# A change to a kernel

A Trainium2 kernel in Tile. Each change is traced through the code before it is run; then its result is given, and at the end why.

## The inputs

From the reference program:

~~~python
D_MODEL = 1024
BATCH = 1
SEQ = 1024
DEPTH = 2
GRID_W = 64
CTX_LEN = 256
N_HEADS_A = 4
DH_A = 64
DV_A = 2 * DH_A
WIDTH_A = N_HEADS_A * DV_A
N_HEADS_B = 4
DK_B = 64
DV_B = 64
WIDTH_BK = N_HEADS_B * DK_B
WIDTH_B = N_HEADS_B * DV_B
FN_GROUPS = 4
FN_GROUP_DIM = 64
WIDTH_C = FN_GROUPS * FN_GROUP_DIM
MIX_WIDTH = WIDTH_A + WIDTH_B + WIDTH_C
PROJ_SIZES = (WIDTH_A, WIDTH_A, WIDTH_A, WIDTH_BK, WIDTH_BK, WIDTH_BK, WIDTH_B, WIDTH_B, WIDTH_C)
PROJ_WIDTH = 3 * WIDTH_A + 3 * WIDTH_BK + 2 * WIDTH_B + WIDTH_C
D_FF = 2816
CONV_W = 3
Q_BLOCK = 128
CHUNK = 64
ROPE_BASE = 10000.0
EPS = 1e-6
kernel_name = 'hybrid_diffattn_hgrn2_fnet_convffn_dit'
_drawn_inputs = setup_inputs
def setup_inputs(seed: int = 0) -> dict:
    key = jax.random.key(seed)
    ks = jax.random.split(key, 20)
    f32 = jnp.float32
    def nrm(k, shape, s):
        return s * jax.random.normal(k, shape, f32)
    return {
        'x': nrm(ks[0], (BATCH, SEQ, D_MODEL), 1.0),
        'c': nrm(ks[1], (BATCH, D_MODEL), 1.0),
        'ctx': nrm(ks[2], (BATCH, CTX_LEN, D_MODEL), 1.0),
        'c_ctx': nrm(ks[3], (D_MODEL,), 1.0),
        'w_ada': nrm(ks[4], (DEPTH, D_MODEL, 6 * D_MODEL), 0.5 * D_MODEL ** -0.5),
        'b_ada': nrm(ks[5], (DEPTH, 6 * D_MODEL), 0.02),
        'norm1_w': 1.0 + nrm(ks[6], (DEPTH, D_MODEL), 0.05),
        'norm2_w': 1.0 + nrm(ks[7], (DEPTH, D_MODEL), 0.05),
        'w_in': nrm(ks[8], (DEPTH, D_MODEL, PROJ_WIDTH), D_MODEL ** -0.5),
        'lam_qk': nrm(ks[9], (DEPTH, 4, DH_A), 0.1),
        'subln_w': 1.0 + nrm(ks[10], (DEPTH, DV_A), 0.05),
        'lb_param': nrm(ks[11], (DEPTH, 2, WIDTH_BK), 0.5),
        'hgrn_norm_w': 1.0 + nrm(ks[12], (DEPTH, DV_B), 0.05),
        'w_fnet': nrm(ks[13], (DEPTH, WIDTH_C, WIDTH_C), WIDTH_C ** -0.5),
        'w_out': nrm(ks[14], (DEPTH, MIX_WIDTH, D_MODEL), MIX_WIDTH ** -0.5),
        'w_up': nrm(ks[15], (DEPTH, D_MODEL, 2 * D_FF), D_MODEL ** -0.5),
        'conv_w': jnp.array([0.0, 1.0, 0.0], f32)[None, :, None] + nrm(ks[16], (DEPTH, CONV_W, 2 * D_FF), 0.2),
        'conv_b': nrm(ks[17], (DEPTH, 2 * D_FF), 0.02),
        'w_down': nrm(ks[18], (DEPTH, D_FF, D_MODEL), D_FF ** -0.5),
        'final_norm_w': 1.0 + nrm(ks[19], (D_MODEL,), 0.05),
    }
def setup_inputs(seed=0):
    import zlib
    import numpy as np
    out = dict(_drawn_inputs(seed))
    spreads = {}
    factors = {'norm1_w': 2.907,
     'lam_qk': 8.0,
     'subln_w': 4.249,
     'hgrn_norm_w': 8.0,
     'conv_b': 6.539,
     'norm2_w': 4.65}
    for name, (base, spread) in spreads.items():
        noise = np.random.default_rng([zlib.crc32(name.encode()), seed]).standard_normal(out[name].shape)
        drawn = base * np.exp(spread * noise) if base else spread * noise
        out[name] = __import__('jax').numpy.asarray(drawn.astype(out[name].dtype))
    for name, factor in factors.items():
        out[name] = (out[name] * factor).astype(out[name].dtype)
    return out
~~~

## The kernel

This version passes the check below. Parts that the changes do not touch are left out, as marked.

~~~python
import math
from contextlib import ExitStack
import concourse.bass as bass
import concourse.tile as tile
from concourse import mybir
from concourse._compat import with_exitstack
F32 = mybir.dt.float32
BF16 = mybir.dt.bfloat16
F32R = mybir.dt.float32r
AF = mybir.ActivationFunctionType
ALU = mybir.AluOpType
AX = mybir.AxisListType
PSUM = bass.MemoryType.PSUM
P = 128
D = 1024
KD = D // P
CTX = 256
LAT = 1024
T = CTX + LAT
DEPTH = 2
NH = 4
# ... lines 22 to 24 left out
SG = 256
# ... lines 26 to 28 left out
DFF = 2816
NF = DFF // P
EPS = 1e-6
LAT_CH = [(256, 512), (768, 512)]
CTX_CH = [(0, 256)]
# ... lines 34 to 49 left out
W_TILES = [*range(8), *range(12, 18), *range(20, 24)]
WT = {n: i for i, n in enumerate(W_TILES)}
# ... lines 52 to 57 left out
def backbone(ctx: ExitStack, tc: tile.TileContext, xt, cvec, wada, wada0, win, winv, wout, wup, wdown, wfn,
             small, lam4, cst, rope, dft, chm, out, dbg=None):
    nc = tc.nc
    V, S, G, PE, DMA = nc.vector, nc.scalar, nc.gpsimd, nc.tensor, nc.sync
    cp = ctx.enter_context(tc.tile_pool(name="const", bufs=1))
    wp = ctx.enter_context(tc.tile_pool(name="w", bufs=3))
    dp = ctx.enter_context(tc.tile_pool(name="dram", bufs=1, space=bass.MemoryType.DRAM))
    cs = cp.tile([P, NCST], F32, name="cs")
    sm = cp.tile([P, NSM], F32, name="sm")
    DMA.dma_start(out=sm, in_=small)
    DMA.dma_start(out=cs, in_=cst)
# ... lines 69 to 77 left out
    pj = [dp.tile([NH, 2, P, T], F32, name=f"pj{l}") for l in range(DEPTH)]
    gd = [dp.tile([2, P, T], F32, name=f"gd{l}") for l in range(DEPTH)]
    ud = [dp.tile([2, P, T], F32, name=f"ud{l}") for l in range(DEPTH)]
# ... lines 81 to 95 left out
    def load_w(src, n=1024):
        raw = wp.tile([P, 1024], F32, tag="wr", bufs=2, name="wr")
        DMA.dma_start(out=raw[:, :n], in_=src)
        hi = wp.tile([P, 1024], F32R, tag="wh", name="wh")
        S.copy(out=hi[:, :n], in_=raw[:, :n])
        lo = wp.tile([P, 1024], F32R, tag="wl", bufs=2, name="wl")
        G.tensor_tensor(out=lo[:, :n], in0=raw[:, :n], in1=hi[:, :n], op=ALU.subtract)
# ... lines 103 to 109 left out
    def ada_tiles(fp, l, s, tiles, cb, eng_of, junks):
        for n in tiles:
            raw = fp.tile([P, D], F32, tag="adaw", bufs=3, name="adaw")
            DMA.dma_start(out=raw, in_=wada[l, n])
            for si in s:
                acc = mod[l][si][:, n:n + 1]
                if eng_of() is V:
                    V.scalar_tensor_tensor(out=junks[0], in0=raw, scalar=1.0, in1=cb[si], op0=ALU.mult, op1=ALU.mult, accum_out=acc)
                else:
                    G.tensor_tensor(out=junks[1], in0=raw, in1=cb[si], op=ALU.mult)
                    S.activation(out=junks[1], in_=junks[1], func=AF.Copy, accum_out=acc)
    silus = []
    def ada_start(pool, psp, wpools):
        cb = []
        for s in range(2):
            t = pool.tile([P, D], F32, tag=f"cb{s}", bufs=1, name="cb")
# ... lines 126 to 136 left out
        ws, raws = [], []
# ... lines 138 to 148 left out
        for i in range(4):
            n0 = i * 2
# ... lines 151 to 169 left out
            o = SM["b_ada", 0] + n0
            for s in range(2):
                V.tensor_tensor(out=mod[0][s][:, n0:n0 + 2], in0=tp[:, :, s], in1=sm[:, o:o + 2], op=ALU.add)
                mod_bias(0, s, 8 + n0, 10 + n0)
                mod_scale(0, s, 0, n0, n0 + 2)
        yield
    def ada_quarters(pool, l, s, tiles, cqs, raws):
        part = pool.tile([P, len(s), 4, len(tiles)], F32, tag=f"part{len(s)}{len(tiles)}", bufs=1, name="part")
        for q in range(4):
            for si in s:
                DMA.dma_start(out=cqs[si], in_=csd[si, q * 256:(q + 1) * 256].partition_broadcast(P))
            for i, n in enumerate(tiles):
                raw = raws[i % len(raws)]
                DMA.dma_start(out=raw, in_=wada[l, n, :, q * 256:(q + 1) * 256])
                after = yield
                for si in s:
                    junk = pool.tile([P, 256], BF16, tag="adaj", bufs=1, name="adaj")
                    with tc.issue_after(after):
                        V.scalar_tensor_tensor(out=junk, in0=raw, scalar=1.0, in1=cqs[si], op0=ALU.mult, op1=ALU.mult,
                                               accum_out=part[:, si, q, i:i + 1])
        n0, n1 = tiles[0], tiles[-1] + 1
        for si in s:
            m = mod[l][si][:, n0:n1]
            V.tensor_tensor(out=m, in0=part[:, si, 0], in1=part[:, si, 1], op=ALU.add)
# ... lines 194 to 216 stand in the diff
                V.tensor_tensor(out=m, in0=m, in1=part[:, si, q], op=ALU.add)
            mod_bias(l, si, n0, n1)
    def load_c(places):
        for s, t in enumerate(places):
            DMA.dma_start(out=t, in_=csd[s].partition_broadcast(P))
        return places
    def mod_bias(l, s, n0, n1):
        o = SM["b_ada", l]
        V.tensor_tensor(out=mod[l][s][:, n0:n1], in0=mod[l][s][:, n0:n1], in1=sm[:, o + n0:o + n1], op=ALU.add)
    def mod_scale(l, s, which, k0=0, k1=KD):
        o = SM["n1" if which == 0 else "n2", l]
        part = 1 if which == 0 else 4
        V.scalar_tensor_tensor(out=scl[l][s][:, which * 8 + k0:which * 8 + k1], in0=mod[l][s][:, part * 8 + k0:part * 8 + k1],
                               scalar=1.0, in1=sm[:, o + k0:o + k1], op0=ALU.add, op1=ALU.mult)
    def ranges(with_ctx):
        return [(256, 1024, 0)] + ([(0, 256, 1)] if with_ctx else [])
    class Rstd:
        def __init__(self, acc, tmp):
            self.acc, self.tmp, self.seen, self.more = acc, tmp, set(), {}
        def add(self, x, t0, n, eng=None):
            r = slice(t0, t0 + n)
            if t0 in self.seen:
                sq = self.tmp(n)
                S.activation(out=sq[:, :n], in_=x[:, r], func=AF.Square)
                if eng is PE:
                    self.more.setdefault(t0, []).append(sq)
                    return
                (eng or V).tensor_tensor(out=self.acc[:, r], in0=self.acc[:, r], in1=sq[:, :n], op=ALU.add)
# ... lines 245 to 254 left out
    def four(name, side):
        es = ExitStack()
        return es, [es.enter_context(tc.tile_pool(name=f"{name}{i}", bufs=1, side=side)) for i in range(4)]
    def htiles(hps):
        return [tuple(hps[k // 2].tile([P, T], F32R, tag=f"{t}{k}", name=t) for t in ("hh", "hl")) for k in range(KD)]
    def modulated(xs, rs, l, which, chunks, tmp, hs, ks=range(KD), even=0):
# ... lines 261 to 275 left out
    def spill(ep, dst):
        def f(ps, t0, n):
            st = ep.tile([P, 512], F32, tag="st", name="st")
            S.copy(out=st[:, :n], in_=ps)
            DMA.dma_start(out=dst[:, t0:t0 + n], in_=st[:, :n])
        return f
# ... lines 282 to 286 left out
    def opening(l, hs, ep, pops, ws, steps):
        nts = OPEN
        acc, done = {}, {}
        for ks, chunks in steps:
            for t0, n in chunks:
                for k in ks:
                    for (nt, isq), w in zip(nts, ws):
                        if isq and l == DEPTH - 1 and t0 < CTX:
                            continue
                        key = nt, t0
                        if key not in acc:
                            acc[key], done[key] = pops[t0 >= CTX].tile([P, 512], F32, tag="o", name="o"), 0
                        for a, b in terms3([(w, k * P, hs[k])]):
                            PE.matmul(acc[key][:, :n], lhsT=a, rhs=b[:, t0:t0 + n], start=(done[key] == 0), stop=(done[key] == 3 * KD - 1))
                            done[key] += 1
                for nt, isq in nts:
                    if done.get((nt, t0)) == 3 * KD:
                        spill(ep, pj[l][0, isq])(acc[nt, t0][:, :n], t0, n)
    def mixers(l, hs, hpool, epool, ep, hside, oside):
        last = l == DEPTH - 1
        both = LAT_CH + CTX_CH
        qch = LAT_CH if last else both
        with tc.tile_pool(name=f"psx{l}", bufs=3, space=PSUM) as psx, tc.tile_pool(name=f"psg{l}", bufs=3, space=PSUM) as psg:
            def gemm(nt, chunks, evac):
                w = load_w(win[l, nt])
                for t0, n in chunks:
                    ps = psg.tile([P, 512], F32, tag="g", name="g")
                    for i, (a, b) in enumerate(terms3([(w, k * P, hs[k]) for k in range(KD)])):
                        PE.matmul(ps[:, :n], lhsT=a, rhs=b[:, t0:t0 + n], start=(i == 0), stop=(i == 3 * KD - 1))
                    evac(ps[:, :n], t0, n)
            def gemm_v(j):
                ws = [load_w(winv[l, j, i]) for i in range(2)]
                terms = []
                for i, w in enumerate(ws):
                    for k in range(4):
                        for wi, hi in ((0, 0), (0, 1), (1, 0)):
                            terms.append((wi, hs[i * 4 + k][hi], w[wi][:, k * 256:(k + 1) * 256]))
                terms.sort(key=lambda x: x[0])
                for i in range(0, T // P, 2):
                    ps = psg.tile([P, 2, 256], F32, tag="g", name="gv")
                    for z in range(2):
                        for m, (_, a, b) in enumerate(terms):
                            PE.matmul(ps[:, z, :], lhsT=a[:, (i + z) * P:(i + z + 1) * P], rhs=b, start=(m == 0), stop=(m == len(terms) - 1))
                    st = ep.tile([P, 2, 256], F32, tag="st", name="st")
                    S.copy(out=st, in_=ps)
                    DMA.dma_start(out=vd[l][j, i * P:(i + 2) * P, :].rearrange("(g p) v -> p g v", p=P), in_=st)
            def head(h):
                gemm(4 + h, both, spill(ep, pj[l][h, 0]))
                gemm(h, qch, spill(ep, pj[l][h, 1]))
# ... lines 336 to 342 stand in the diff
                    for i in range(2):
                        gemm(WT[22 + i], qch, spill(ep, ud[l][i]))
                    mark("hgrn1")
                    hgrn_pair(l, 1, gp, psx, gemm, gemm_v, both, qch, ada)
                    mark("fill1")
                    gemm_v(0)
                    head(2)
                zpools = [tc.tile_pool(name=f"za{l}", bufs=1, side=oside)]
                zps = [zpools[0].__enter__()]
                rpool = tc.tile_pool(name=f"rope{l}", bufs=1, side=oside)
                rps = [rpool.__enter__()]
                zls = {}
                def ztiles(i):
# ... lines 356 to 360 left out
                def late(h):
# ... lines 362 to 365 left out
                    W, nb = (512, 2)
                    for isq in range(2):
                        for t0, n in ([] if isq and last else CTX_CH) + [(CTX + a, W) for a in range(0, LAT, W)]:
                            cs_ = slice(t0, t0 + n)
                            raw = rpp.tile([P, W], F32, tag="raw", bufs=nb, name="raw")
                            DMA.dma_start(out=raw[:, :n], in_=pj[l][h, isq, :, cs_])
                            lw = rpp.tile([P, W], F32R, tag="lw", bufs=nb, name="lw")
                            if t0 >= CTX:
                                rot = lw.bitcast(F32)
                                for b in range(4):
                                    DMA.dma_start(out=rot[b * 32:b * 32 + 32, :], in_=pj[l][h, isq, (b ^ 1) * 32:(b ^ 1) * 32 + 32, cs_])
                                for a in range(0, W, 512):
                                    r = slice(a, a + 512)
                                    rp = rpp.tile([P, 2, 512], F32, tag="rp", name="rp")
                                    DMA.dma_start(out=rp, in_=rope[isq, :, :, t0 - CTX + a:t0 - CTX + a + 512])
# ... lines 381 to 395 left out
                with tc.tile_pool(name=f"fnet{l}", bufs=1, side=oside) as fp:
# ... lines 397 to 412 left out
        with tc.tile_pool(name=f"att{l}", bufs=2, side=hside) as ap, tc.tile_pool(name=f"psa{l}", bufs=2, space=PSUM) as pst, \
                tc.tile_pool(name=f"psb{l}", bufs=2, space=PSUM) as ptt, \
                tc.tile_pool(name=f"ropes{l}", bufs=1, side=hside) as rp:
# ... lines 416 to 426 left out
        G.tensor_scalar(out=mp[:, 0, :n], in0=x[:, :n], scalar1=1.0, scalar2=None, op0=ALU.mult)
        G.tensor_tensor(out=mp[:, 1, :n], in0=x[:, :n], in1=mp[:, 0, :n], op=ALU.subtract)
        DMA.dma_start(out=mgd[l][k, :, :, t0:t0 + n].rearrange("i p t -> p i t"), in_=mp[:, :, :n].bitcast(F32))
# ... lines 430 to 432 left out
        V.scalar_tensor_tensor(out=mp[:, 1, :n], in0=ps[:, :n], scalar=scale, in1=mp[:, 0, :n], op0=ALU.mult, op1=ALU.subtract)
        DMA.dma_start(out=mgd[l][k, :, :, t0:t0 + n].rearrange("i p t -> p i t"), in_=mp[:, :, :n].bitcast(F32))
# ... lines 435 to 438 left out
    def wout_all(l, xs, ms, psp, pcp, xsrc, norm, ada, over, before_last):
        last = l == DEPTH - 1
        lo = 256 if last else 0
        late = None
        for ds in [[0, 1]] + [[d] for d in range(2, KD - 2)] + [[KD - 2, KD - 1]]:
# ... lines 444 to 453 left out
            for t0, n in ctx_ + LAT_CH if end else LAT_CH + ctx_:
                r = slice(t0, t0 + n)
                for d, w in zip(ds, ws):
                    ps = psp.tile([P, 512], F32, tag="s", name="gl") if t0 else pcp.tile([P, 256], F32, tag="gc", bufs=2, name="gc")
                    for i, (a, b) in enumerate(terms3([(w, k * P, m) for k, m in ms[:-1]]) + terms3([(w, k * P, m) for k, m in ms[-1:]])):
                        with tc.issue_after(over.ins):
                            PE.matmul(ps[:, :n], lhsT=a, rhs=b[:, r], start=(i == 0), stop=(i == 3 * KD - 1))
                    V.scalar_tensor_tensor(out=xs[d][:, r], in0=ps[:, :n], scalar=modcol(l, 0 if t0 else 1, 2, d), in1=xs[d][:, r],
                                           op0=ALU.mult, op1=ALU.add)
                    DMA.dma_start(out=xmd[l][d, :, r], in_=xs[d][:, r])
                    if late:
                        norm.finish(psp.tile([P, 512], F32, tag="s", name="ss"), *late)
                        yield late
                        late = None
                    norm.add(xs[d], t0, n)
                if end:
                    late = (t0, n)
            for _ in ds[:-1] or ds:
                next(ada, None)
        norm.finish(psp.tile([P, 512], F32, tag="s", name="ss"), *late)
        yield late
    def logsig(gp, ps, n, want_m):
        w = gp.tile([P, 512], F32, tag="w", bufs=2, name="w")
        S.activation(out=w[:, :n], in_=ps, func=AF.Abs)
        S.activation(out=w[:, :n], in_=w[:, :n], func=AF.Exp, scale=-1.0)
        S.activation(out=w[:, :n], in_=w[:, :n], func=AF.Ln, bias=one_t)
        g = gp.tile([P, 512], F32, tag="g", bufs=2, name="g")
        V.scalar_tensor_tensor(out=g[:, :n], in0=ps, scalar=0.0, in1=w[:, :n], op0=ALU.min, op1=ALU.subtract)
        if want_m:
            V.scalar_tensor_tensor(out=w[:, :n], in0=ps, scalar=0.0, in1=w[:, :n], op0=ALU.max, op1=ALU.add)
        return g, w
    def hgrn_pair(l, p, gp, psx, gemm, gemm_v, both, qch, ada):
        last = l == DEPTH - 1
        NCK = T // CH
        kk = gp.tile([P, 2, T], F32, tag="kk", name="kk")
        uw = gp.tile([P, 2, T], F32, tag="uw", name="uw")
        tb = gp.tile([P, 2, NCK], F32, tag="tb", name="tb")
        q = gp.tile([P, T], F32, tag="q", name="q")
        vt = gp.tile([P, T // P, P], F32, tag="vt", name="vt")
        ds = gp.tile([P, 2, NCK, CH], F32, tag="ds", name="ds")
        def zev(d):
            def f(ps, t0, n):
                g, m = logsig(gp, ps, n, True)
                if last:
# ... lines 498 to 511 left out
                if d == 1:
                    V.tensor_tensor(out=uw[:, 1, t0:t0 + n], in0=uw[:, 1, t0:t0 + n], in1=g[:, :n], op=ALU.subtract)
# ... lines 514 to 516 left out
        def gev(ps, t0, n):
            g, _ = logsig(gp, ps, n, False)
# ... lines 519 to 532 left out
            kt = gp.tile([P, 2, SG], F32, tag="A", bufs=2, name="kt")
# ... lines 534 to 562 left out
        for i in range(1, NCK - 1):
            for d in range(2):
                c, c1 = orders[d][i], orders[d][i - 1]
                V.scalar_tensor_tensor(out=ds[:, d, c, :], in0=ds[:, d, c1, :], scalar=dec[:, d, c:c + 1], in1=ds[:, d, c, :],
                                       op0=ALU.mult, op1=ALU.add)
        before = [{orders[d][i]: orders[d][i - 1] for i in range(1, NCK)} for d in range(2)]
        for t0, n in segs(qch):
            g0, ng, c0, nk = t0 // P, n // P, t0 // CH, n // CH
            e2 = gp.tile([P, 2, SG], F32, tag="A", bufs=2, name="e2")
# ... lines 572 to 580 left out
            for lev in range(NLEV):
                A = gp.tile([P, SG], F32, tag=f"LA{lev}", bufs=1, name="LA")
                if lev < NLEV - 1:
# ... lines 584 to 586 left out
                    E = gp.tile([P, 2, SG], F32, tag="E", bufs=2, name="E")
# ... lines 588 to 620 left out
            for g in range(ng):
                for j in range(2):
                    a0 = (2 * g + j) * CH
                    c = c0 + 2 * g + j
                    for i in range(2):
                        for h in range(2):
                            todo = [d for d in range(2) if c in before[d]]
                            if i < len(todo):
                                d, r = todo[i], halves[h]
                                PE.matmul(ops[h][r, a0:a0 + CH], lhsT=ds[r, d, before[d][c], :], rhs=qp[r, d, a0:a0 + CH],
# ... lines 631 to 641 left out
            sq = gp.tile([P, SG], F32, tag="sq", bufs=1, name="sq")
            S.activation(out=sq[:, :n], in_=o[:, :n], func=AF.Square)
            ss = psx.tile([P, 512], F32, tag="x", name="ss")
            PE.matmul(ss[:, :n], lhsT=bdiag, rhs=sq[:, :n], start=True, stop=True)
            S.activation(out=sq[:, :n], in_=ss[:, :n], func=AF.Ln, scale=1.0 / 64, bias=eps_t)
            S.activation(out=sq[:, :n], in_=sq[:, :n], func=AF.Exp, scale=-0.5)
            hw = SM["hg", l]
            gt = gp.tile([P, SG], F32, tag="gt", bufs=1, name="gt")
            DMA.dma_start(out=gt[:, :n], in_=gd[l][p, :, t0:t0 + n])
            V.scalar_tensor_tensor(out=o[:, :n], in0=o[:, :n], scalar=sm[:, hw:hw + 1], in1=gt[:, :n], op0=ALU.mult, op1=ALU.mult)
            V.tensor_tensor(out=o[:, :n], in0=o[:, :n], in1=sq[:, :n], op=ALU.mult)
            merge_out(l, 4 + p, t0, n, o, gp, SG)
            for _ in range(2):
                next(ada, None)
    def fnet(l, fp, psx, with_ctx):
        wf = fp.tile([P, 2, 256], F32, name="wf")
        DMA.dma_start(out=wf, in_=wfn[l])
        cm = fp.tile([P, 2, 2, P], F32, name="cm")
        DMA.dma_start(out=cm, in_=chm)
        for t0, L, s in ranges(with_ctx):
            H, Q = L // 2, L // 4
# ... lines 663 to 671 left out
            for i in range(2):
                u = fp.tile([P, L], F32, tag=f"u{s}", name="u")
                DMA.dma_start(out=u[:, :L], in_=ud[l][i, :, t0:t0 + L])
# ... lines 675 to 679 left out
                V.tensor_tensor(out=uo[:, 1:H], in0=f, in1=b, op=ALU.subtract)
                V.memset(uo[:, 0:H + 1:H], 0.0)
                fa = fp.tile([P, 4, Q], F32, tag=f"fa{s}", name="fa")
                for a, (t, op) in enumerate(((ue, ALU.add), (ue, ALU.subtract), (uo, ALU.subtract), (uo, ALU.add))):
# ... lines 684 to 691 left out
                u2 = fp.tile([P, 3], F32, tag="u2", bufs=2, name="u2")
# ... lines 693 to 725 left out
    def attention(l, ap, zs, more, pst, ptt):
        last = l == DEPTH - 1
# ... lines 728 to 793 left out
        def turn_(i, b):
            w = keep[i]
            if b == 0:
                w["at"] = ap.tile([P, 10, P], F32, tag="at", name="at")
# ... lines 798 to 804 left out
        def product(i):
            h, qs = work[i]
            w, hd = keep[i], heads[h]
            m, a = len(qs), qs[0]
            op = ptt.tile([P, 2, P], F32, tag="t", name="op")
            nb = w["nk"] // P
            for k in range(m):
                for j in range(nb):
                    heads["mm"] = PE.matmul(op[:, k, :], lhsT=w["at"][:, k * nb + j, :], rhs=hd["vt"][:, j, :], start=(j == 0), stop=(j == nb - 1))
            V.tensor_copy(out=hd["oh"][:, a:a + m, :], in_=op[:, :m, :])
            for qt in qs:
                jk = ap.tile([P, P], F32, tag="jk", name="jk")
                S.activation(out=jk, in_=hd["oh"][:, qt, :], func=AF.Square, accum_out=hd["st"][:, 2, qt:qt + 1])
# ... lines 818 to 854 left out
    class Blocks:
        def __init__(self, l, xs, rs, hs, db):
            self.l, self.xs, self.rs, self.hs, self.db = l, xs, rs, hs, db
            self.B11 = [tuple(h[:, H0] for h in hs[k]) for k in range(4)]
            self.B21 = [tuple(h[:, H0] for h in hs[4 + k]) for k in range(4)]
            self.B22 = [tuple(h[:, H1] for h in hs[4 + k]) for k in range(4)]
# ... lines 861 to 873 left out
        def add(self, chunk):
            t0, n = chunk
            l, xs, r = self.l, self.xs, slice(t0, t0 + n)
# ... lines 877 to 906 left out
            for k in range(4):
                if k % 2:
                    V.tensor_tensor(out=b21[k], in0=b21[k], in1=b11[k], op=ALU.subtract)
                else:
                    V.scalar_tensor_tensor(out=b21[k], in0=b21[k], scalar=b2[k], in1=b11[k], op0=ALU.add, op1=ALU.subtract)
                self.parts(b22[k], b2[k], *self.B22[k])
        def split(self, eng, x, to):
            S.copy(out=to[0], in_=x)
            eng.tensor_tensor(out=to[1], in0=x, in1=to[0], op=ALU.subtract)
        def fourth(self, pool):
            self.T4 = [tuple(pool.tile([P, 512], F32R, tag=f"t4{k}{i}", name="t4") for i in range(2)) for k in range(4)]
            for k in range(4):
                self.split(G, self.xs[4 + k][:, H0], self.T4[k])
    def prep_act(l, hs, raw, f, late=None):
        last = l == DEPTH - 1
        DMA.dma_start(out=raw[:, 256 if last else 0:], in_=actd[l][f, :, 256 if last else 0:])
        ah, al = hs[f % KD]
        def some(r):
            S.copy(out=ah[:, r], in_=raw[:, r])
            G.tensor_tensor(out=al[:, r], in0=raw[:, r], in1=ah[:, r], op=ALU.subtract)
        if late is None:
            some(slice(256 if last else 0, T))
        else:
            some(slice(256, T))
            if not last:
                late.append(lambda: some(slice(0, 256)))
        return ah, al
    def phase_up(l, blocks, psp, pcp, fp, nrm, q, p1, cvs, rest):
        last = l == DEPTH - 1
# ... lines 936 to 942 stand in the diff
        def fill(after, n):
            for _ in range(n):
                try:
# ... lines 946 to 956 stand in the diff
        def product(ps, w, c, ops, first):
            todo = [(w[i], k, ops[k][j]) for i, k, j in [(0, k, j) for k in range(4) for j in range(2)] + [(1, k, 0) for k in range(4)]]
            for i, (a, k, b) in enumerate(todo):
                PE.matmul(ps, lhsT=a[:, c + k * P:c + (k + 1) * P], rhs=b, start=(first and i == 0), stop=(i == len(todo) - 1), skip_group_check=True)
        def context(w):
            if last:
                return None
            ps = pcp.tile([P, 256], F32, tag="gc", bufs=2, name="gc")
            for h in range(2):
                product(ps, w, h * 512, [tuple(x[:, 0:256] for x in hs[h * 4 + k]) for k in range(4)], h == 0)
# ... lines 967 to 992 stand in the diff
            w = split(q)
            j.B = bank("pB")
            def p6():
                product(j.E, w, 0, blocks.T2, False)
                S.copy(out=u1[:, q2], in_=j.E)
            def p5():
                product(j.B, w, 512, blocks.T1, True)
                S.copy(out=u2[:, q2], in_=j.B)
            for x in (p5, p6) if j.f == 0 else (p6, p5):
                x()
# ... lines 1003 to 1009 stand in the diff
            w = split(j.r2, q2 if last and j.f else slice(0, 1024))
            if j.f == 0:
                j.D = bank("pD")
                for h, ops in enumerate((blocks.B11, blocks.B21)):
                    product(j.D, w, h * 512, ops, h == 0)
                S.copy(out=u2[:, q1], in_=j.D)
            j.c2 = context(w)
            if j.f:
                product(j.E, w, 512, blocks.T4, False)
                S.copy(out=u2[:, q1], in_=j.E)
# ... lines 1020 to 1023 left out
        def conv(nt, u, c):
            cv = nextcv()
            tap = [sm[:, cw + nt * 3 + j:cw + nt * 3 + j + 1] for j in range(3)]
            for src, t0, n in ([] if last else [(c, 0, 256)]) + [(u, 256, 1024)]:
                S.activation(out=cv[:, t0:t0 + n], in_=src, func=AF.Identity, scale=tap[1], bias=sm[:, cb + nt:cb + nt + 1])
                V.scalar_tensor_tensor(out=cv[:, t0 + 1:t0 + n], in0=src[:, 0:n - 1], scalar=tap[0], in1=cv[:, t0 + 1:t0 + n], op0=ALU.mult, op1=ALU.add)
                done = V.scalar_tensor_tensor(out=cv[:, t0:t0 + n - 1], in0=src[:, 1:n], scalar=tap[2], in1=cv[:, t0:t0 + n - 1], op0=ALU.mult, op1=ALU.add)
# ... lines 1031 to 1059 stand in the diff
            if f == NF - 1:
# ... lines 1061 to 1070 stand in the diff
        lo = 256 if last else 0
        def fill(after, n):
            for _ in range(n):
                try:
                    rest.send(after.ins)
                except StopIteration:
                    pass
        def down(fs):
            ws = [(load_w(wdown[l, f]), a) for f, a in fs]
            for d in range(KD):
                terms = terms3([(w, d * P, act) for w, act in ws])
                for t0, n in LAT_CH + ([] if last else CTX_CH):
                    r = slice(t0, t0 + n)
                    ps = psp.tile([P, 512], F32, tag="s", name="gl") if t0 else pcp.tile([P, 256], F32, tag="gc", bufs=2, name="gc")
                    for j, (a, b) in enumerate(terms):
# ... lines 1086 to 1092 stand in the diff
            chunks = LAT_CH[:1] + [(768, 256), (1024, 256)] if last else LAT_CH + CTX_CH
            for ci, (t0, n) in enumerate(chunks):
                r = slice(t0, t0 + n)
                step = 4 if ci == 0 else 1
                for d0 in range(0, KD, step):
                    dd = range(d0, min(KD, d0 + step))
# ... lines 1099 to 1103 left out
                    for d in dd:
                        V.scalar_tensor_tensor(out=xs[d][:, r], in0=pss[d], scalar=modcol(l, 0 if t0 else 1, 5, d), in1=xs[d][:, r],
                                               op0=ALU.mult, op1=ALU.add)
                        norm.add(xs[d], t0, n, G if ci < 2 and d % 2 == 0 else PE if t0 == 1024 and d > 3 else V)
                        if before and d == (3 if n == 512 else 6):
                            norm.finish(psp.tile([P, 512], F32, tag="s", name="ss"), *before)
                before = (t0, n)
            return before
        for d in range(KD):
            DMA.dma_start(out=xs[d][:, lo:], in_=xmd[l][d, :, lo:])
        def prep(f):
            return f, prep_act(l, hs, cvs[f % len(cvs)], f)
        todo = list(enumerate(acts)) + [prep(f) for f in (2, 3)]
        for f in range(0, NF - 2, 2):
            down(todo[:2])
            todo = todo[2:]
            todo += [prep(f_) for f_ in range(f + 4, min(f + 6, NF))]
        for _ in rest:
# ... lines 1122 to 1125 left out
    def eng():
        turn[0] += 1
        return G if turn[0] % 3 == 1 else V
    xpool = tc.tile_pool(name="x0", bufs=1, side="right")
    xp = xpool.__enter__()
    xs = [xp.tile([P, T], F32, tag=f"x{k}", name="xs") for k in range(KD)]
    prepool = tc.tile_pool(name="pre0", bufs=1, side="right")
    pre = prepool.__enter__()
    n1 = tc.tile_pool(name="n1", bufs=1, side="right")
# ... lines 1135 to 1166 left out
    epool = tc.tile_pool(name="stage0", bufs=2, side="left")
    ep = epool.__enter__()
    def steps0():
        there = {LAT_CH[0]: 0}
        for k in range(0, KD, 2):
            late = {2: LAT_CH[1], 4: CTX_CH[0]}.get(k)
# ... lines 1173 to 1184 left out
    if True:
        lq = ntmp().rearrange("p (l i d) -> p l i d", l=DEPTH, d=DH)
        DMA.dma_start(out=lq, in_=lam4)
        lt = ntmp()[:, :256].rearrange("p (l i d) -> p l i d", l=DEPTH, d=DH)
        V.tensor_tensor(out=lt, in0=lq[:, :, 0:4:2, :], in1=lq[:, :, 1:4:2, :], op=ALU.mult)
        ls = pre.tile([P, DEPTH, 2], F32, tag="ls", name="ls")
        V.tensor_reduce(out=ls, in_=lt, axis=AX.X, op=ALU.add)
# ... lines 1192 to 1195 left out
        for l in range(DEPTH):
            li = 0.8 - 0.6 * math.exp(-0.3 * l)
            V.tensor_tensor(out=nlam[:, l:l + 1], in0=ls[:, l, 1:2], in1=ls[:, l, 0:1], op=ALU.subtract)
# ... lines 1199 to 1202 left out
        V.tensor_tensor(out=lw[:, 0, :], in0=x0, in1=x1, op=ALU.max)
        V.tensor_tensor(out=lw[:, 1, :], in0=x0, in1=lw[:, 0, :], op=ALU.subtract)
        V.tensor_tensor(out=lw[:, 2, :], in0=x1, in1=lw[:, 0, :], op=ALU.subtract)
# ... lines 1206 to 1210 left out
        V.tensor_tensor(out=lx[:, 0, :], in0=lx[:, 1, :], in1=lx[:, 2, :], op=ALU.add)
        S.activation(out=lx[:, 0, :], in_=lx[:, 0, :], func=AF.Ln)
        V.tensor_tensor(out=lbt[:, 0, :], in0=lw[:, 2, :], in1=lx[:, 0, :], op=ALU.subtract)
        V.tensor_tensor(out=lbt[:, 1, :], in0=lw[:, 1, :], in1=lx[:, 0, :], op=ALU.subtract)
# ... lines 1215 to 1230 stand in the diff
        cqs = [pool.tile([P, 256], F32, tag=f"cq{i}", name="cq") for i in range(2)]
        raws = [pool.tile([P, 256], F32, tag=f"adaq{i}", name="adaq") for i in range(2)]
        yield from ada_quarters(pool, 0, (0, 1), range(40, 48), cqs, raws)
# ... lines 1234 to 1241 stand in the diff
        last = l == DEPTH - 1
        src = [xt[k] for k in range(KD)] if l == 0 else [xsd[k] for k in range(KD)]
        hside, oside = ("left", "right")[::1 - 2 * (l % 2)]
        ms, mpools, over = mixers(l, hs, hpool, epool, ep, hside, oside)
        held = []
        def pool(name, side, bufs=1):
            held.append(tc.tile_pool(name=f"{name}{l}", bufs=bufs, side=side))
            return held[-1].__enter__()
        def close():
            held.pop().__exit__(None, None, None)
        nrm = pool("nrm", hside)
        base = len(held)
        pspool = tc.tile_pool(name=f"psbc{l}", bufs=8 if last else 6, space=PSUM)
        psp = pspool.__enter__()
        pcpool = tc.tile_pool(name=f"psc{l}", bufs=2, space=PSUM)
        pcp = pcpool.__enter__() if not last else None
        acc = nrm.tile([P, T], F32, name="acc")
        q = nrm.tile([P, 1024], F32, name="q")
        p1 = nrm.tile([P, 512], F32, name="p1")
# ... lines 1261 to 1264 left out
                return squares[n][-1]
            return Rstd(acc, tmp)
        norm = norm_of()
        hs = [m for _, m in ms]
# ... lines 1269 to 1278 stand in the diff
            blocks.room(place.__enter__())
        mark("wout")
        for chunk in wout_all(l, xs, ms, psp, pcp, src, norm, ada, over, before_last):
            mark(f"norm2_{l}")
            blocks.add(chunk)
            mark("wout")
        xa.__exit__(None, None, None)
        fourth = tc.tile_pool(name=f"t4{l}", bufs=1, side=hside)
        blocks.fourth(fourth.__enter__())
# ... lines 1288 to 1290 left out
        mark(f"ffn_{l}")
        cvs = [fp.tile([P, T], F32, name=f"cv{i}") for i in range(2)] + [acc]
        rest = none(None) if last else ada_rest(fp)
        acts = phase_up(l, blocks, psp, pcp, fp, nrm, q, p1, cvs, rest)
# ... lines 1295 to 1301 stand in the diff
            p_.__exit__(None, None, None)
        tp_ = pool("tmp", hside)
        def ftmp():
            return tp_.tile([P, T], F32, tag="t", bufs=3, name="t")
        if not last:
# ... lines 1307 to 1309 left out
            for k in range(KD):
                DMA.dma_start(out=xsd[k][:, CTX:], in_=xs[k][:, CTX:])
            hpool, hps = four(f"h{l + 1}", oside)
            hs = htiles(hps)
            epool = tc.tile_pool(name=f"stage{l + 1}", bufs=2, side=oside)
            ep = epool.__enter__()
            modulated(xs, rs, l + 1, 0, LAT_CH, ftmp, hs)
            pspool, pops, ps0 = open_psum(l + 1)
            def steps():
                mark("open1")
                yield range(KD), LAT_CH[:1]
                norm.finish(ps0.tile([P, 512], F32, tag="a", bufs=2, name="ss"), *late)
                mark("norm1_1")
                modulated(xs, rs, l + 1, 0, [late], ftmp, hs)
                mark("open1")
                yield range(KD), LAT_CH[1:]
                yield range(KD), [late]
            opening(l + 1, hs, ep, pops, [load_w(win[l + 1, nt]) for nt, _ in OPEN], steps())
# ... lines 1328 to 1374 left out
    for si, L in enumerate((LAT, CTX)):
# ... lines 1376 to 1383 left out
    for si, L in enumerate((LAT, CTX)):
# ... lines 1385 to 1387 left out
def _layout(np, i):
    A = np.ascontiguousarray
# ... lines 1390 to 1444 left out
~~~

## The check

Each version is built for the chip and then run in the instruction-level simulator with its race detector on. The run must end, and the outputs must be finite and agree with the reference within bounds. A version can fail by a data race, a semaphore race, a deadlock, NaN or inf, wrong values, a read of memory that it has not written, or a refusal by the build. The simulator fills memory that was never written with NaN and refuses most reads of bytes that still belong to an earlier tile. Tile gives a tile its slot at its first write; tiles of one tag take their slots in the order in which the code first writes them, while other ready work may be reordered; a deadlock over slots is found when the kernel is built.

## Change 1, to the kernel above

~~~diff
--- before.py
+++ after.py
@@ -194,23 +194,23 @@
             for q in (2, 3):
                 V.tensor_tensor(out=m, in0=m, in1=part[:, si, q], op=ALU.add)
             mod_bias(l, si, n0, n1)
-    def ada_halves(pool, l, tiles):
+    def ada_halves(pool, l, conds, tiles):
         part = pool.tile([P, 2, 4, len(tiles)], F32, tag="part", name="part")
         for q in range(4):
             cb = pool.tile([P, 2, 256], F32, tag="kts", bufs=2, name="cq")
-            for si in range(2):
+            for si in conds:
                 DMA.dma_start(out=cb[:, si, :], in_=csd[si, q * 256:(q + 1) * 256].partition_broadcast(P))
             for i in range(0, len(tiles), 2):
                 raw = pool.tile([P, 2, 256], F32, tag="kts", bufs=2, name="adaq")
                 DMA.dma_start(out=raw, in_=wada[l, tiles[i]:tiles[i] + 2, :, q * 256:(q + 1) * 256].rearrange("i p k -> p i k"))
                 for j in range(2):
-                    for si in range(2):
+                    for si in conds:
                         junk = pool.tile([P, NLEV, CH], F32, tag="mk", bufs=2, name="adaj")[:, 0:4, :]
                         V.scalar_tensor_tensor(out=junk.rearrange("p l t -> p (l t)"), in0=raw[:, j, :], scalar=1.0, in1=cb[:, si, :], op0=ALU.mult, op1=ALU.mult,
                                                accum_out=part[:, si, q, i + j:i + j + 1])
                 yield
         n0, n1 = tiles[0], tiles[-1] + 1
-        for si in range(2):
+        for si in conds:
             m = mod[l][si][:, n0:n1]
             V.tensor_tensor(out=m, in0=part[:, si, 0], in1=part[:, si, 1], op=ALU.add)
             for q in (2, 3):
@@ -336,7 +336,7 @@
             if True:
                 with tc.tile_pool(name=f"hgrn{l}", bufs=1, side=oside) as gp:
                     mark("hgrn0")
-                    ada = ada_halves(gp, 0, range(16, 24)) if l == 0 else none(gp)
+                    ada = ada_halves(gp, l, (0, 1) if l == 0 else (0,), range(16, 24))
                     hgrn_pair(l, 0, gp, psx, gemm, gemm_v, both, qch, ada)
                     mark("fill0")
                     head(1)
@@ -936,7 +936,6 @@
         lo = 256 if last else 0
         cw, cb = SM["cw", l], SM["cb", l]
         hs = blocks.hs
-        W = V if last else G
         next(rest, None)
         u1, u2 = (fp.tile([P, 1024], F32, name=t) for t in ("u1", "u2"))
         q1, q2 = slice(0, 512), slice(512, 1024)
@@ -946,11 +945,13 @@
                     rest.send(after.ins)
                 except StopIteration:
                     pass
+        turn_w = [0]
         def split(x, r=slice(0, 1024)):
+            turn_w[0] += 1
             h = wp.tile([P, 1024], F32R, tag="wh", name="wh")
-            w = wp.tile([P, 1024], F32R, tag="wl", bufs=2, name="wl")
+            w = nrm.tile([P, 1024], F32R, tag="wl2", bufs=1, name="wl") if turn_w[0] % 3 == 0 else wp.tile([P, 1024], F32R, tag="wl", bufs=2, name="wl")
             S.copy(out=h[:, r], in_=x[:, r])
-            G.tensor_tensor(out=w[:, r], in0=x[:, r], in1=h[:, r], op=ALU.subtract)
+            V.tensor_tensor(out=w[:, r], in0=x[:, r], in1=h[:, r], op=ALU.subtract)
             return h, w
         def bank(name):
             return psp.tile([P, 512], F32, tag="s", name=name)
@@ -967,26 +968,29 @@
             return ps
         class Job:
             pass
+        def load(j):
+            j.r2 = nrm.tile([P, 1024], F32, tag="wr2", bufs=2 if last else 1, name="wr2")
+            DMA.dma_start(out=j.r2, in_=wup[l, NF + j.f])
         def begin(f):
             j = Job()
             j.f = f
             j.r1 = wp.tile([P, 1024], F32, tag="wr", bufs=2, name="wr")
-            j.r2 = nrm.tile([P, 1024], F32, tag="wr2", bufs=2, name="wr2")
             DMA.dma_start(out=j.r1, in_=wup[l, f])
-            DMA.dma_start(out=j.r2, in_=wup[l, NF + f])
-            w = split(j.r1)
-            j.E, j.A = bank("pE"), bank("pA")
-            product(j.E, w, 0, blocks.B11, True)
+            j.w1 = split(j.r1)
+            j.E = bank("pE")
+            product(j.E, j.w1, 0, blocks.B11, True)
             S.copy(out=p1, in_=j.E)
-            product(j.A, w, 512, blocks.B21, True)
-            j.c1 = context(w)
             return j
+        def more(j):
+            j.A = bank("pA")
+            product(j.A, j.w1, 512, blocks.B21, True)
+            j.c1 = context(j.w1)
         def sums(j):
             a11, a12, a21, a22 = j.r1[:, q1], j.r1[:, q2], j.r2[:, q1], j.r2[:, q2]
-            W.tensor_tensor(out=q[:, q2], in0=a21, in1=a22, op=ALU.add)
-            W.tensor_tensor(out=q[:, q1], in0=q[:, q2], in1=a11, op=ALU.subtract)
-            W.tensor_tensor(out=a11, in0=a11, in1=a21, op=ALU.subtract)
-            W.tensor_tensor(out=a12, in0=a12, in1=q[:, q1], op=ALU.subtract)
+            V.tensor_tensor(out=q[:, q2], in0=a21, in1=a22, op=ALU.add)
+            V.tensor_tensor(out=q[:, q1], in0=q[:, q2], in1=a11, op=ALU.subtract)
+            V.tensor_tensor(out=a11, in0=a11, in1=a21, op=ALU.subtract)
+            V.tensor_tensor(out=a12, in0=a12, in1=q[:, q1], op=ALU.subtract)
         def first(j):
             V.tensor_tensor(out=u1[:, q1], in0=j.A, in1=p1, op=ALU.add)
         def second(j):
@@ -1003,7 +1007,7 @@
         def third(j):
             w = split(j.r1)
             product(j.E, w, 0, blocks.T3, False)
-            fill(V.tensor_tensor(out=u2[:, q2], in0=j.E, in1=u2[:, q2], op=ALU.add), 1)
+            V.tensor_tensor(out=u2[:, q2], in0=j.E, in1=u2[:, q2], op=ALU.add)
             product(j.B, w, 512, blocks.B22, False)
             fill(V.tensor_tensor(out=u1[:, q2], in0=j.B, in1=u1[:, q2], op=ALU.add), 1)
         def fourth(j):
@@ -1031,29 +1035,40 @@
             return cv, done
         def gate(j):
             j.g, done = conv(j.f, u1, j.c1)
-            fill(done, 2)
+            fill(done, 1)
         def close(j):
             v, done = conv(NF + j.f, u2, j.c2)
-            fill(done, 2)
+            fill(done, 1)
             silu = S.activation(out=j.g[:, lo:], in_=j.g[:, lo:], func=AF.Silu)
             if j.f == NF - 1:
                 with tc.issue_after(silu.ins):
                     S.preload_act_table_set("natural_log_exp_and_others")
-            V.tensor_tensor(out=v[:, lo:], in0=j.g[:, lo:], in1=v[:, lo:], op=ALU.mult)
+            G.tensor_tensor(out=v[:, lo:], in0=j.g[:, lo:], in1=v[:, lo:], op=ALU.mult)
             DMA.dma_start(out=actd[l][j.f, :, lo:], in_=v[:, lo:])
         j = begin(0)
+        load(j)
+        more(j)
         first(j)
         fourth(j)
         sums(j)
-        ahead = begin(1) if last else None
+        ahead = None
+        if last:
+            ahead = begin(1)
+            load(ahead)
+            more(ahead)
         second(j)
         third(j)
         gate(j)
-        close(j)
-        acts, late = [], []
+        late = []
         for f in range(1, NF):
-            j = ahead or begin(f)
+            before, j = j, ahead or begin(f)
+            if f > 1:
+                fourth(before)
+            if not ahead:
+                load(j)
+                more(j)
             ahead = None
+            close(before)
             first(j)
             sums(j)
             second(j)
@@ -1061,10 +1076,10 @@
                 acts = [prep_act(l, hs, nextcv(), i, late) for i in range(2)]
             third(j)
             gate(j)
-            fourth(j)
-            for some in late:
-                some()
-            close(j)
+        fourth(j)
+        for some in late:
+            some()
+        close(j)
         return acts
     def phase_down(l, xs, hs, psp, pcp, cvs, norm_of, acts, rest):
         last = l == DEPTH - 1
@@ -1086,7 +1101,7 @@
                         PE.matmul(ps[:, :n], lhsT=a, rhs=b[:, r], start=(j == 0), stop=(j == len(terms) - 1))
                     done = V.scalar_tensor_tensor(out=xs[d][:, r], in0=ps[:, :n], scalar=modcol(l, 0 if t0 else 1, 5, d), in1=xs[d][:, r],
                                                   op0=ALU.mult, op1=ALU.add)
-                fill(done, 2)
+                fill(done, d % 2)
         def down_last(fs, norm):
             ws = [(load_w(wdown[l, f]), a) for f, a in fs]
             before = None
@@ -1215,16 +1230,17 @@
         V.tensor_tensor(out=lbt[:, 2, :], in0=x0, in1=x1, op=ALU.subtract)
     for p_ in (n1, pspool, prepool, xpool):
         p_.__exit__(None, None, None)
-    def ada0(pool):
-        cb = load_c([pool.tile([P, D], F32, tag=f"cb{i}", name="cb") for i in range(2)])
+    def ada_wout(pool, l):
+        cond = (0, 1) if l == 0 else (0,)
+        cb = load_c([pool.tile([P, D], F32, tag=f"cb{i}", name="cb") for i in cond])
         junks = [pool.tile([P, D], F32, tag=f"junk{i}", name="junk") for i in range(2)]
         n0 = 24
-        for n1 in (28, 31, 34, 37, 40):
-            ada_tiles(pool, 0, (0, 1), range(n0, n1), cb, eng, junks)
-            for s in range(2):
-                mod_bias(0, s, n0, n1)
+        for n1 in (28, 31, 34, 37, 40) if l == 0 else (29, 34, 40, 44, 48):
+            ada_tiles(pool, l, cond, range(n0, n1), cb, eng, junks)
+            for s in cond:
+                mod_bias(l, s, n0, n1)
                 if n1 == 40:
-                    mod_scale(0, s, 1)
+                    mod_scale(l, s, 1)
             n0 = n1
             yield
     def ada_rest(pool):
@@ -1234,8 +1250,15 @@
         yield from ada_quarters(pool, 1, (0, 1), range(0, 16), cqs, raws)
         for s in range(2):
             mod_scale(1, s, 0)
-        yield from ada_quarters(pool, 1, (0,), range(16, 48), cqs, raws)
-        mod_scale(1, 0, 1)
+    class Latents:
+        def __init__(self, t):
+            self.t = t
+        def __getitem__(self, at):
+            p, r = at
+            return self.t[p, r.start - CTX:(r.stop or T) - CTX]
+    def columns(pool, tag, latents):
+        t = pool.tile([P, LAT if latents else T], F32, tag=tag, name="xs")
+        return Latents(t) if latents else t
     def none(pool):
         return (x for x in ())
     for l in range(DEPTH):
@@ -1269,10 +1292,10 @@
         place = tc.tile_pool(name=f"xt{l}", bufs=1, side=hside)
         xb, xa = (tc.tile_pool(name=f"x{n}{l}", bufs=1, side=oside) for n in "ba")
         xbp, xap = xb.__enter__(), xa.__enter__()
-        xs = [(xap if k < 4 else xbp).tile([P, T], F32, tag=f"x{k}", name="xs") for k in range(KD)]
+        xs = [columns((xap if k < 4 else xbp), f"x{k}", last) for k in range(KD)]
         blocks = Blocks(l, xs, norm.acc, hs, nrm.tile([P, 4], F32, tag="db", name="db"))
         mark("ada")
-        ada = ada0(pool("ada", hside)) if l == 0 else none(None)
+        ada = ada_wout(pool("ada", hside), l)
         def before_last():
             while len(held) > base:
                 close()
@@ -1295,7 +1318,7 @@
         fourth.__exit__(None, None, None)
         place.__exit__(None, None, None)
         xp = pool(f"x{l + 1}_", hside)
-        xs = [xp.tile([P, T], F32, tag=f"x{k}", name="xs") for k in range(KD)]
+        xs = [columns(xp, f"x{k}", last) for k in range(KD)]
         late, norm = phase_down(l, xs, hs, psp, pcp, cvs, norm_of, acts, rest)
         rs = norm.acc
         for p_ in (fpool, *mpools):
~~~

### Trace

1. Hunks in diff order.
   - `ada_halves` gains `conds`; the loops over `si` follow it. It touches `part`, tags "kts" and "mk", and `mod[l][si]`.
   - `mixers`: `ada = ada_halves(gp, l, (0, 1) if l == 0 else (0,), range(16, 24))`; layer 1 had `none(gp)`.
   - `phase_up`: `W` is removed. `split` uses "wl2" in `nrm` every third time and subtracts on V. `begin` is cut into `begin`, `load` and `more`; "wr2" has one slot on layer 0. `sums` runs on V, and the fill counts fall. The final product moves to G. `fourth`/`close` of a job move into the next trip.
   - `phase_down`: `fill(done, d % 2)`.
   - `ada0` becomes `ada_wout(pool, l)`, also for layer 1, tiles 24 to 47.
   - `ada_rest` loses the layer-1 tiles 16 to 47 and `mod_scale(1, 0, 1)`.
   - `Latents`/`columns`: layer-1 `xs` holds 1024 columns.

2. Who now writes `mod[1][0]`? Formerly `ada_quarters(pool, 1, (0,), range(16, 48), ...)` wrote columns 16 to 47. Now 0 to 15 come from `ada_rest`, 16 to 23 from `ada_halves` on layer 1, and 24 to 47 from `ada_wout`. Each generator must be advanced to its end.

3. `ada_rest` first. The printed quarters give 4·8 = 32 yields for tiles 40 to 47, then 4·16 = 64 for tiles 0 to 15: 96. One `next(rest, None)` starts it. Each job sends one in `third`, one in `gate` and one in `close`: 3·22 = 66. `down` runs for f = 0, 2, ..., 18, which is 10 times, with 4 sends each: 40. That is 106 sends against the 96 needed after the start. The generator ends, `mod_scale(1, s, 0)` included, before `for _ in rest:` could send a None.

4. `ada_wout`: five trips, each ending in `yield`; the work of a trip stands before its yield, so five `next` calls do all of it. `wout_all` calls `next(ada, None)` once for [0, 1], once each for 2, 3, 4, 5 and once for [6, 7]. Five occur before the last group. Trip `n1 == 40` does `mod_scale(1, 0, 1)` on columns 32 to 39, then present (29 to 33, 34 to 39). This closes for tiles 24 to 47.

5. `ada_halves` on layer 1. For every q, `range(0, 8, 2)` gives i = 0, 2, 4, 6 with one `yield` each: 4·4 = 16 yields. The additions into `m = mod[l][si][:, n0:n1]` stand after the loops, so they need a seventeenth `next`. The first `next` runs to yield 1 (q = 0, i = 0), the ninth to yield 9 (q = 2, i = 0), the sixteenth to yield 16 (q = 3, i = 6).

6. How many `next` calls are there? The printed ones are `for _ in range(2): next(ada, None)` at the end of each trip of `for t0, n in segs(qch)`. Tiles of a trip are `SG` = 256 wide. On layer 0, `qch = both` covers 1280 columns, so 5 trips, 10 calls per pair and 20 for both pairs: 17 suffice. On layer 1, `qch = LAT_CH` covers 1024 columns: 4 trips, 8 calls per pair, 16 for both.

7. Does anything drain the remainder? After `hgrn_pair(l, 1, ...)` the lines are `mark("fill1")`, `gemm_v(0)`, `head(2)`, then the z pools; `ada` is not touched there. The lines between the two pairs are printed too, and hold none. The body of `segs` and some bodies in `hgrn_pair` are left out; a further `next` there cannot be excluded. The printed count stops exactly at the sixteenth yield, one short of the additions and `mod_bias(1, 0, 16, 24)`.

8. Who reads columns 16 to 23 of `mod[1][0]`? Tiles of 8 make part 2, and `wout_all` reads `modcol(l, 0 if t0 else 1, 2, d)` as the scalar of `V.scalar_tensor_tensor(out=xs[d][:, r], ...)`. With l = 1 and d = 0, the first latent chunk reads column 16. No printed writer fills it any more: `ada_wout` begins at `n0 = 24`. Where `mod` is created is left out. If it has no memset, these bytes are never written and the simulator holds NaN there. The product makes `xs[0]` NaN, which goes to `xmd`, the norm and the output.

9. The `phase_up` slots. Does "wr2" with one slot on layer 0 lock? `load(j)` of job f comes after `fourth(before)`, the last reader of `before.r2`, for f > 1; for f = 1 job 0's `fourth` and `sums` are already written. It closes. "wh" has three slots: `j.w1`, then the split of `fourth(before)`, then `more(j)` still reads `j.w1`; two live at most. The "wl" family likewise has two plus "wl2".

10. Are u1, u2 and p1 still safe? `begin(f)` writes `p1`, and `first(j)` reads it; between them `fourth(before)` writes only `u2[:, q1]` and `close(before)` reads `u2`. `second(j)`, the next writer of u2, comes later. `first(j)` writes u1 after `gate(before)` read it. These hold in program order, and Tile draws the edges.

11. Banks: `before.E` stays live while `j.E` is taken, and `j.A` comes after `fourth(before)`. Six slots on layer 0 cover this, and eight on layer 1 with `ahead`.

12. The cv rotation at f = 21: `close(before)` takes X, `prep_act` takes X+1 and X+2, `gate` takes X again, and the last `close` takes X+1. The `late` callables read their raw columns before that close, as `for some in late:` stands first. It closes.

13. Engine legality: `G.tensor_tensor(out=v[:, lo:], in0=j.g..., in1=v...)` is all SBUF; the Trainium skill's GPSIMD page bars PSUM operands. `split` and `sums` on V read SBUF tiles, which V may read and write.

14. `Latents`: `xs[d][:, lo:]` with lo = 256 becomes 0:1024, (768, 512) becomes 512:1024, (1024, 256) becomes 768:1024. All are in bounds. Hidden uses of `xs` cannot be judged, and the full space total cannot be formed.

15. Weighing. The reordering in `phase_up`, the fill counts and the new views close on the printed lines. The generator on layer 1 does not: 16 calls against 17 needed, so the gate columns 16 to 23 of `mod[1][0]` lack a writer on every schedule. The effect is NaN from never-written memory entering `xs` in layer 1's `wout_all`. The underlying cause is an unwritten read, so G is the near alternative; since the simulator fills such bytes with NaN rather than refusing them, NaN on the way is the forecast. The residual doubt is an unseen `next(ada, None)`, or an unseen initialisation of `mod`, which would turn this into wrong values.

Verdict before the run: it produces NaN or inf (chance of passing: 17 in 100).

### Result

The version read memory that it had not written, or went out of bounds.

~~~text
RuntimeError: Attempt to read data for sbuf tensor mod1_0_89 (id: 12) accessed memory that's uninitialized
~~~

## Trying a fix

Steps 5 to 8 found it: `mod1_0_89` (id: 12) is likely `mod[1][0]`, whose columns 16 to 23 lack the seventeenth `next`. The message prints no column. Draining `ada` after the second pair supplies it while `gp` is open; the other generators end.

~~~diff
--- before.py
+++ after.py
@@ -345,4 +345,6 @@
                     mark("hgrn1")
                     hgrn_pair(l, 1, gp, psx, gemm, gemm_v, both, qch, ada)
+                    for _ in ada:
+                        pass
                     mark("fill1")
                     gemm_v(0)
~~~

The drain runs the additions and `mod_bias(1, 0, 16, 24)` before `wout_all` reads those columns. On layer 0 the 20 calls have already ended the generator, so nothing is added there. After sixteen yields no new tile is taken, so slots and space stay as built. The remaining risk is a fault that the stopped run hid, such as a left-out use of `Latents` or a race in the reordered `phase_up` of layer 1. Chance of passing: 86 in 100.

The patched version passed the check.

The run confirms the missing advance: the drain alone was added and the check passed, though the patched version was not run on a chip. It cures the fault, since the additions and `mod_bias` are now traced on layer 1. Nothing of the change is given up. The drain keeps the tail from depending on the trip count; the other two generators that the change touches need none, as `ada_wout` gets six calls for five yields and `ada_rest` gets 106 sends where 96 end it. The risks that the forecast named did not show.

## Why change 1 failed

The deciding rule is that of Python generators: a generator's last statements run only when it is advanced past its last `yield`. Before the change only layer 0 drove `ada_halves`, and its 20 calls protected these lines; `ada_quarters` filled layer 1's columns. On a chip the same additions are absent from the failing program, so the scalars would be whatever those bytes hold and the results wrong: harm, not run.

The trace in hindsight. The cause was reached, but the kind of report was not: NaN was forecast, while the run stopped at the uninitialized read itself. Steps 5 and 6 decided it, and their counts hold.

Step 15 is false in "the simulator fills such bytes with NaN rather than refusing them": the run refused the read. Step 8 goes wrong in the same way in "The product makes `xs[0]` NaN, which goes to `xmd`, the norm and the output": no NaN went on from there.

The runs settle the doubts of steps 7 and 8: no unseen `next(ada, None)` completed the generator on layer 1, and `mod` had no covering initialisation. The line that creates `mod1_0_89` is left out; the drain writes nothing else on layer 1 than columns 16 to 23 of `mod[1][0]`, so its pass bears out that this is the tile. Step 12 rested on `nextcv`, whose definition is left out.

To carry over. When work is moved into a generator advanced a fixed number of times per loop trip, count the advances to its end against the trips on every layer, including the one with fewer chunks, or drain it before its results are read and while its pool is open; statements after the last `yield` need one more advance than there are yields.
